# A change to a kernel

A Trainium2 kernel in raw Bass. Each change is traced through the code before it is run; then its result is given, and at the end why.

## The inputs

From the reference program:

~~~python
D_MODEL = 1024
BATCH = 1
SEQ = 256
DEPTH = 2
N_MIXERS = 2
HEAD_DIM = 64
MEM_LEN = 256
MEM_HEADS = 4
MEM_WIDTH = MEM_HEADS * HEAD_DIM
MIX_WIDTH = D_MODEL - MEM_WIDTH
CONV_WIDTH = 31
MOBA_HEADS = MIX_WIDTH // HEAD_DIM
MOBA_BLOCK = 256
MOBA_TOPK = 3
Q_CHUNK = 64
N_GROUPS = 4
EXPERTS_PER_GROUP = 8
EXPERT_TOPK = 2
D_EXPERT = 512
LN_EPS = 1e-5
DEEPNORM_ALPHA = (2 * DEPTH) ** 0.25
DEEPNORM_BETA = (8 * DEPTH) ** -0.25
N_CONV_LAYERS = (DEPTH + 1) // 2
N_MOBA_LAYERS = DEPTH // 2
ROPE_THETA = 10000.0
NORM_EPS = 1e-6
Q_BLOCK = 128
BIG = 1e9
NSA_HEADS = 8
NSA_KV_GROUPS = 2
NSA_HEADS_PER_GROUP = NSA_HEADS // NSA_KV_GROUPS
CMP_BLOCK = 32
CMP_STRIDE = 16
CMP_HIDDEN = 256
SLC_BLOCK = 64
SLC_TOPK = 16
WINDOW = 512
NSA_WIDTH = NSA_HEADS * HEAD_DIM
NSA_KV_WIDTH = NSA_KV_GROUPS * HEAD_DIM
DIFF_HEADS = 4
DIFF_QK_WIDTH = DIFF_HEADS * 2 * HEAD_DIM
DIFF_V_DIM = 2 * HEAD_DIM
DIFF_WIDTH = DIFF_HEADS * DIFF_V_DIM
SGU_CHUNK = 128
SGU_GROUPS = 4
SGU_WIDTH = 512
def setup_inputs(seed=0):
    out = dict(first_inputs(seed))
    for name, value in second_inputs(seed + 1).items():
        if name != "x":
            out[name + "_2"] = value
    return out
def setup_inputs(seed=0):
    import zlib
    import numpy as np
    out = dict(_drawn_inputs(seed))
    spreads = {}
    factors = {'conv_ln_g': 5.135,
     'conv_ln_b': 3.993,
     'b_rg': 7.473,
     'b_re': 5.455,
     'cmp_pos_k_2': 34.195,
     'cmp_pos_v_2': 3.013,
     'diff_lk1_2': 5.392,
     'diff_lk2_2': 22.432,
     'sgu_norm_2': 7.36,
     'b_merge_2': 8.0,
     'diff_subln_2': 2.715}
    for name, (base, spread) in spreads.items():
        noise = np.random.default_rng([zlib.crc32(name.encode()), seed]).standard_normal(out[name].shape)
        drawn = base * np.exp(spread * noise) if base else spread * noise
        out[name] = __import__('jax').numpy.asarray(drawn.astype(out[name].dtype))
    for name, factor in factors.items():
        out[name] = (out[name] * factor).astype(out[name].dtype)
    return out
~~~

## The kernel

This version passes the check below. Parts that the changes do not touch are left out, as marked.

~~~python
import math
import numpy as np
import concourse.bass as bass
from concourse import mybir
from collections import namedtuple
from contextlib import ExitStack
F = mybir.dt.float32
FR = mybir.dt.float32r
I32 = mybir.dt.int32
ACT = mybir.ActivationFunctionType
ALU = mybir.AluOpType
AX = mybir.AxisListType
# ... lines 13 to 46 left out
    at, cols = {}, []
    k = 0
    for name, a in c.items():
        at[name] = (k, a.shape[1])
# ... lines 51 to 54 left out
    def then_inc(self, sem, by=1):
        return self
# ... lines 57 to 61 left out
class Seq:
# ... lines 63 to 65 left out
    def put(self, *key):
        self.n += 1
        self.names[key] = self.n
        return 1
    def name(self, *key):
        self.names[key] = self.n
    def at(self, *key):
        return 0 if self.known is None else self.known[key]
    def has(self, *key):
        return self.known is not None and key in self.known
    def wait_ge(self, sem, value):
        if value > self.seen.get(id(sem), 0):
            self.e.wait_ge(sem, value)
            self.seen[id(sem)] = value
    def own(self, but=0):
        self.wait_ge(self.done, self.n - but)
# ... lines 82 to 84 left out
        self.before, slot.unit, self.freed, self.after = slot.unit, self, None, None
# ... lines 86 to 94 left out
class Piece:
    def __init__(self, k, unit, ap, hi, lo, before):
        self.k, self.unit, self.ap, self.before = k, unit, ap, before
        a, n = ap.shape[1], ap.shape[2]
        self.a = a
        self.hi, self.lo = (t[:, 0:a * n].rearrange("p (a n) -> p a n", a=a) for t in (hi, lo))
# ... lines 101 to 104 left out
        self.before, self.value, self.need, self.need_a, self.banks, self.turns = None, None, None, None, None, None
# ... lines 106 to 112 left out
def major(w, n0, n1):
    return w.rearrange("(p c) n -> p c n", p=128)[:, :, n0:n1]
def rows(w, n0, n1):
    return w.rearrange("(c p) n -> p c n", p=128)[:, :, n0:n1]
def two(a):
    return a.rearrange("p (t d) -> p t d", t=2)
def eights(a):
    return a[:, 0:2048].rearrange("p (c t) -> p c t", c=8)
def program(nc, I, out):
    const_at, const_np = constants()
    with ExitStack() as ctx:
        def sem(name):
            return ctx.enter_context(nc.semaphore(name))
        def sb(name, n, dt=F, of=ctx):
            return of.enter_context(nc.sbuf_tensor(name, [128, n], dt))
        def scope(*spec):
            with ExitStack() as s2:
                return [sb(name, n, dt, s2) for name, n, dt in spec]
        pe_done, act_done, dve_done, pool_done = (sem(x + "_done") for x in ("pe", "act", "dve", "pool"))
# ... lines 132 to 135 left out
        OVER = ("hot", "hotw", "rows", "rowsin", "g0in", "g0", "g1in", "g1", "u0in", "u0", "u1in", "u1", "silu", "gated",
                "turn", "turned", "d0in", "d0", "d1in", "d1", "y", "back", "added", "rolled", "next")
        over = {x: sem("over_" + x) for x in OVER}
        ring = [Slot(sb(f"ring{i}", UNIT)[:, :], sem(f"ring{i}_in"), sem(f"ring{i}_in2")) for i in range(4)]
        extra = [Slot(None, sem(f"extra{i}_in"), sem(f"extra{i}_in2")) for i in range(4)]
        X = two(sb("X", 2048)[:, :])
        CST = sb("CST", const_np.shape[1])
        EYE, MASK, UNSEEN = (sb(x, n, FR)[:, :] for x, n in (("EYE", 128), ("MASK", 128), ("UNSEEN", 64)))
        SM = sb("SM", 384)
        VT = sb("VT", 132)
        WR = sb("WR", 2 * 8 * 36)
        BR = sb("BR", 72)
        RB = sb("RB", 144)[:, :].rearrange("p (l k n) -> p l k n", l=2, k=2)
        GF = sb("GF", 32)[:, :].rearrange("p (l k c) -> p l k c", l=2, k=2)
        GN = sb("GN", 32)[:, :].rearrange("p (l k c) -> p l k c", l=2, k=2)
        W2 = sb("W2", 512)
        CS = sb("CS", 512)
        FLAG = sb("FLAG", 2, I32)
        NLAM = sb("NLAM", 2)[:, :]
        COS, SIN = CS[:, 0:256], CS[:, 256:512]
        ps = ctx.enter_context(nc.psum_tensor("ps", [128, 8, 512], F))
# ... lines 157 to 180 left out
        def cut(u, ap):
            pool = into["pool"]
            hi, lo, before = pool.pop(0)
            pieces.append(Piece(len(pieces), u, ap, hi, lo, before))
            pool.append((hi, lo, pieces[-1]))
            feeds[into["name"]][1] += 1
            u.freed = [(1, ("lo", pieces[-1].k))]
# ... lines 188 to 198 left out
        def wide(w, lo, hi):
            for n in range(lo, hi, 512):
                dense(major(w, n, min(n + 512, hi)), 8, min(512, hi - n))
        with ExitStack() as b1:
            GB, MK, MV = (sb(x, n, F, b1) for x, n in (("GB", 2048), ("MK", 1024), ("MV", 512)))
# ... lines 204 to 206 left out
            MIX, MOE = [], []
            for l in range(2):
                AR, XH, XL, YH, YL, *W = scope((f"ARm{l}", 11144, F), *[(f"{x}m{l}", 2048, FR) for x in ("XH", "XL", "YH", "YL")],
                                               *[(f"W{x}m{l}{i}", 2048, FR) for x in "HL" for i in range(2)])
                MIX.append((W, (eights(XH), eights(XL)), (YH, YL), AR))
# ... lines 212 to 221 left out
                            cut(u, u.ap[:, :, n:n + 256])
                    wide(w, 512, 768)
                    wide(w, 1280, 1536)
                else:
                    wide(I["moba_w_in"][0], 0, 2560)
                for n in range(0, 1024, 512):
                    dense(rows(I["w_o"][l], n, n + 512), 8, 512)
                t = scope((f"XHe{l}", 2048, FR), (f"XLe{l}", 2048, FR), (f"Ge{l}", 512, FR), (f"CTe{l}", 1024, FR),
                          (f"YHe{l}", 1024, FR), (f"YLe{l}", 1024, FR), (f"ARM{l}", 3464, F),
                          *[(f"rx{l}{i}", UNIT, F) for i in range(4)])
                for i, s in enumerate(extra):
                    s.ap, s.unit = t[7 + i][:, :], None
                k = turn[0] % 4
                slots = extra[:1] + ring[k:] + ring[:k] + extra[1:]
                MU = [[None] * 3 for _ in range(16)]
                order = [(pair, q) for pair in range(14) for q in range(3)]
                order += [(14, 0), (14, 1), (15, 0), (15, 1), (14, 2), (15, 2)]
                for n, (pair, q) in enumerate(order):
                    us = []
                    for x in range(2):
                        e = (l, (2 * pair + x) // 8, (2 * pair + x) % 8)
                        if q < 2:
                            src = major(I[("w_gate", "w_up")[q]][e], 0, 512), 8, 512
                        else:
                            src = I["w_down"][e].rearrange("(p c) n -> p c n", p=128), 4, 1024
                        u = Unit(*src, slots[0], 2 if n == 4 or n > 45 else 1)
                        if slots[0] in extra:
                            u.after = (l, extra.index(slots[0]))
                        slots.append(slots.pop(0))
                        u.freed = [(0, ("moe", l, pair, q, h)) for h in range(2)]
                        us.append(u)
                    loads.extend((u, h) for h in range(us[0].halves) for u in us)
                    MU[pair][q] = us
                _, XP = scope((f"over{l}", 5632, F), (f"XP{l}", 2048, F))
# ... lines 256 to 262 stand in the diff
        k = turn[0] % 4
        into["ring"], WORK = (ring[k:] + ring[:k])[0:3], (ring[k:] + ring[:k])[3].ap
        turn[0] = 0
        for l in range(2):
            with ExitStack() as m:
                O2 = [sb(f"{x}{l}", 3072, FR, m) for x in ("OH", "OL")]
                AB, = scope((f"AB{l}", 10752, F))
                MXH, MXL, AM = scope((f"MXH{l}", 2048, FR), (f"MXL{l}", 2048, FR), (f"AM{l}", 4608, F))
            FH, FL, AF = scope((f"FH{l}", 5632, FR), (f"FL{l}", 5632, FR), (f"AF{l}", 1536, F))
            B2.append((O2, AB, MXH, MXL, AM, FH, FL, AF))
            begin(f"in{l}", CV)
            w = I["w_in_2"][l]
            wide(w, 512, 768)
            wide(w, 0, 512)
            RAWS.append([])
            for k, n in enumerate(("cmp_k_w1_2", "cmp_v_w1_2")):
                u = unit(I[n][l].rearrange("(j p) n -> p j n", p=128), 16, 256)
                u.freed = [(0, ("cmp", l, k))]
                RAWS[l].append(u)
            wide(w, 1280, 1408)
            for lo, hi in ((768, 1280), (1304, 2840), (3352, 3864), (2840, 3352)):
                wide(w, lo, hi)
            for br in range(3):
                for h in range(2):
                    k = 1024 * br + 512 * h
                    wide(I["w_merge_2"][l], k, k + 512)
                    dense(rows(I["w_branch_%s_2" % "abc"[br]][l], 512 * h, 512 * h + 512), 4, 512)
            for n in range(0, 1024, 512):
                dense(rows(I["w_out_2"][l], n, n + 512), 8, 512)
            begin(f"ffn{l}", CV)
            for n in range(0, D_FF, 512):
                for w in ("w_ffn1_2", "w_ffn3_2"):
                    wide(I[w][l], n, min(n + 512, D_FF))
            w2 = rows(I["w_ffn2_2"][l], 0, 1024)
            for c0 in range(0, 22, 4):
# ... lines 298 to 303 left out
        def take(key, i=None):
            if i is None:
                spun[0] += 1
                i = spun[0] % 8
            last = held.get(i)
            if last is not None:
                assert a.known is None or a.has(*last) or v.has(*last), last
                if a.has(*last):
                    p.wait_ge(act_done, a.at(*last))
                if v.has(*last):
                    p.wait_ge(dve_done, v.at(*last))
            held[i], tile_in[key] = key, i
            return banks[i]
        def tile(*key):
            return banks[tile_in[key]]
# ... lines 319 to 327 left out
            while s.made < min(2 * (k + i + 1) + halves, 2 * (k + n)):
                split(pieces[s.made // 2], s.made % 2)
                s.made += 1
        def half(pc, q):
            h = pc.a // 2
            return slice(h, pc.a) if q else slice(0, h)
        def a_split(pc, q):
            cs = half(pc, q)
            landed(a, pc.unit, q)
            if pc.before:
                a.wait_ge(pe_done, p.at("piece", pc.before.k))
            a.e.activation(pc.hi[:, cs], pc.ap[:, cs], ACT.Copy).then_inc(act_done, a.put("hi", pc.k, q))
        def v_split(pc, q):
            cs = half(pc, q)
            v.wait_ge(act_done, a.at("hi", pc.k, q))
            v.e.tensor_tensor(pc.lo[:, cs], pc.ap[:, cs], pc.hi[:, cs].bitcast(F),
                              ALU.subtract).then_inc(dve_done, v.put("lo", pc.k, q))
            v.name("lo", pc.k)
        def a_next(feed, i, halves=2):
            ahead(a, a_split, feed, i, halves)
        def v_next(feed, i, halves=2):
            ahead(v, v_split, feed, i, halves)
        def p_piece(feed, i):
            return pieces[feeds[feed][0] + i]
        def p_half(pc, c):
            p.wait_ge(dve_done, v.at("lo", pc.k, 0 if c < pc.a // 2 else 1))
        def p_feat(key, pc, n0, src, nk=8, bank=None, ready=None):
            o = take(key, bank)[:, 0:256]
            for c in range(nk):
                p_half(pc, c)
                if ready:
                    p.wait_ge(dve_done, v.at(ready, c - c % 2))
                p.e.matmul(o, pc.hi[:, c, n0:n0 + 128], src[0][:, c, :], start=c == 0, stop=False)
                p.e.matmul(o, pc.hi[:, c, n0:n0 + 128], src[1][:, c, :], start=False, stop=False)
# ... lines 362 to 367 stand in the diff
                xh, xl = (s[:, c, t * 128:t * 128 + 128] for s in src)
                p_half(pc, c)
                if ready:
                    p.wait_ge(dve_done, v.at(*ready(c)))
                if between and c == cs[4]:
                    between()
                p.e.matmul(o, xh, pc.hi[:, c, :], start=first and c == cs[0], stop=False)
                p.e.matmul(o, xl, pc.hi[:, c, :], start=False, stop=False)
                m = p.e.matmul(o, xh, pc.lo[:, c, :], start=False, stop=last and c == cs[-1])
            m.then_inc(pe_done, p.put(*key))
            p.name("piece", pc.k)
        def p_transposed(tag, src, ready):
            for t in range(2):
                sv = src[:, t, :].rearrange("p (d c) -> p c d", c=8)
                ready(t)
                for c0 in (0, 4):
                    b = take((tag, t, c0))
                    for c in range(4):
                        m = p.e.transpose(b[:, c * 128:c * 128 + 128], sv[:, c0 + c, :], C("ident"))
                    m.then_inc(pe_done, p.put(tag, t, c0))
        def turned_part(dst, t, c0):
            return dst[:, c0:c0 + 4, 128 * t:128 * t + 128]
        def a_transposed(tag, dst):
            for t in range(2):
                for c0 in (0, 4):
                    pv = tile(tag, t, c0).rearrange("p (c t) -> p c t", c=4)
                    a.wait_ge(pe_done, p.at(tag, t, c0))
                    a.e.activation(turned_part(dst[0], t, c0), pv, ACT.Copy).then_inc(act_done, a.put("hi", tag, t, c0))
        def v_transposed(tag, dst):
            for t in range(2):
                for c0 in (0, 4):
                    pv = tile(tag, t, c0).rearrange("p (c t) -> p c t", c=4)
                    v.wait_ge(act_done, a.at("hi", tag, t, c0))
                    v.e.tensor_tensor(turned_part(dst[1], t, c0), pv, turned_part(dst[0], t, c0).bitcast(F),
                                      ALU.subtract).then_inc(dve_done, v.put(tag, t, c0))
# ... lines 403 to 409 left out
        def v_layer_norm(tag, t, gb, parts, src, between=None):
# ... lines 411 to 418 left out
            v.e.scalar_tensor_tensor(X[:, t, :], src[:, t, :], mv[:, 0:1], GB[:, 0, :], ALU.subtract,
# ... lines 420 to 432 left out
        def v_halves(hi, lo, x):
            v.e.tensor_copy(hi, x).then_inc(dve_done, v.put())
            v.own()
            return v.e.tensor_tensor(lo, x, hi.bitcast(F), ALU.subtract)
# ... lines 437 to 507 left out
        def a_turned(j):
            for t in range(2):
# ... lines 510 to 514 left out
                a.e.activation(j.PT[:, 0:j.heads, 0:nk, 128 * t:128 * t + 128], o,
                               ACT.Copy).then_inc(act_done, a.put("t", j.tag, t))
# ... lines 517 to 634 left out
        ms = tuple(eights(t) for t in MIX[0][2])
        def pe_memory():
# ... lines 637 to 644 left out
            for j in range(2):
                p_feat(("mk", j), pc, j * 128, ms)
# ... lines 647 to 658 left out
        def act_memory():
            a.wait_ge(cst_in, 16)
            a.e.activation(EYE, C("ident"), ACT.Copy).then_inc(act_done, a.put())
            a.e.activation(UNSEEN, C("madd"), ACT.Copy).then_inc(act_done, a.put())
            a.e.activation(MASK, C("before"), ACT.Copy, scale=NEG).then_inc(act_done, a.put("mask"))
# ... lines 664 to 667 left out
            for t in range(2):
                a.wait_ge(pe_done, p.at("mv", t))
                a.e.activation(MV[:, t, :], tile("mv", t)[:, 0:256], ACT.Copy).then_inc(act_done, a.put("mv", t))
# ... lines 671 to 721 left out
        def a_head_upper(j):
            a.wait_ge(pe_done, p.at("out", j.tag))
            a.e.activation(y_part(0, j.part)[0], tile("out", j.tag)[:, 0:256], ACT.Copy).then_inc(act_done, a.put("upper", j.tag))
        def v_head_lower(j):
            hi, lo = y_part(0, j.part)
            v.wait_ge(act_done, a.at("upper", j.tag))
            v.e.tensor_tensor(lo, tile("out", j.tag)[:, 0:256], hi.bitcast(F),
                              ALU.subtract).then_inc(dve_done, v.put("out", j.tag))
            v.name("y0", j.part)
        def v_head_out(l):
            def out(j):
                hi, lo = y_part(l, j.part)
                o = tile("out", j.tag)[:, 0:256]
                v.wait_ge(pe_done, p.at("out", j.tag))
                v_halves(hi, lo, o).then_inc(dve_done, v.put("out", j.tag))
# ... lines 737 to 760 left out
        def pe_conv():
            p.wait_ge(dve_done, v.at("x0", 1, 4))
            for s, n in enumerate(U_ORDER):
                pc = p_piece("mix0", 2 + s // 2)
                p_feat(("u", n), pc, (s % 2) * 128, MIX[0][1], bank=4 + s % 4)
# ... lines 766 to 797 left out
        def act_conv():
# ... lines 799 to 805 left out
            for s, n in enumerate(U_ORDER):
# ... lines 807 to 812 left out
                if n > 11:
                    a.wait_ge(pe_done, p.at("u", n))
                    a.e.activation(QM[0][:, n - 12, :], o, ACT.Copy, scale=SCALE).then_inc(act_done, a.put("u", n))
# ... lines 816 to 843 left out
            a_warm(ACT.Silu)
            for t in range(2):
                ts = slice(128 * t, 128 * t + 128)
                for j in range(6):
                    a.wait_ge(dve_done, v.at("normed", j // 2, t))
                    g_, b_ = VT[:, 6 + j:7 + j], VT[:, 12 + j:13 + j]
                    a.e.activation(SIL[:, j, ts], HC[:, j, ts], ACT.Silu, bias=b_,
                                   scale=g_).then_inc(act_done, a.put("conv out", j, t))
        def dve_conv():
# ... lines 853 to 866 left out
            def gated(j):
# ... lines 868 to 874 left out
            for s, n in enumerate(U_ORDER):
# ... lines 876 to 879 left out
                if 6 <= n < 12:
                    gated(n - 6)
# ... lines 882 to 897 left out
            for n, (k, j) in enumerate(taps_c):
# ... lines 899 to 902 left out
                if n == 10:
                    v.own(1)
                    v.e.tensor_tensor(HC[:, 0:2, :], HC[:, 0:2, :], bc_mid(M0, 2),
                                      ALU.subtract).then_inc(dve_done, v.put("c", 0))
# ... lines 907 to 912 left out
            v.e.tensor_tensor(HC[:, 2, :], HC[:, 2, :], M0, ALU.subtract).then_inc(dve_done, v.put("c", 2))
# ... lines 914 to 924 left out
            v.e.scalar_tensor_tensor(SD, tile("squares")[:, 0:256], 1.0 / 768, SD, ALU.mult,
                                     ALU.subtract).then_inc(dve_done, v.put("conv var"))
            v.name("squares")
            for t in range(2):
                ts = slice(128 * t, 128 * t + 128)
                v.e.tensor_tensor(HC[:, :, ts], HC[:, :, ts], bc_mid(MEAN[:, ts], 6), ALU.subtract).then_inc(dve_done, v.put())
# ... lines 931 to 936 left out
                for i in range(3):
                    hi, lo = (x[:, 512 * i:512 * i + 512].rearrange("p (j t) -> p j t", j=2)[:, :, ts] for x in MIX[0][2])
                    v.wait_ge(act_done, a.at("conv out", 2 * i + 1, t))
                    v_halves(hi, lo, SIL[:, 2 * i:2 * i + 2, ts]).then_inc(dve_done, v.put("y0", 2 * i, t))
                    v.name("y0", 2 * i + 1, t)
        def centred(j, x, ready):
            v.wait_ge(pe_done, ready)
            v.e.scalar_tensor_tensor(HC[:, j, :], x, VT[:, j:j + 1], M0, ALU.add, ALU.subtract).then_inc(dve_done, v.put("c", j))
# ... lines 945 to 955 left out
        def pe_moba():
# ... lines 957 to 960 left out
            for n in range(12):
                if n % 2 == 0:
                    pc = p_piece("mix1", n // 2)
                p_feat(("qk", n), pc, (n % 2) * 128, MIX[1][1])
# ... lines 965 to 969 left out
            for j in range(2):
                p_feat(("qm", j), pc, j * 128, MIX[1][1])
# ... lines 972 to 975 left out
        def act_moba():
# ... lines 977 to 982 left out
            for n in range(12):
                if n % 2 == 0:
                    a_next("mix1", n // 2)
                if n < 6:
                    a.wait_ge(pe_done, p.at("qk", n))
                    a.e.activation(MQ[:, n, :], tile("qk", n)[:, 0:256], ACT.Copy,
                                   scale=SCALE).then_inc(act_done, a.put("qk", n))
            for k in range(3):
                a_next("mix1", 6 + k)
                a.wait_ge(pe_done, p.at("v", k, 1))
                a.e.activation(MVV[:, 1, 256 * k:256 * k + 256], tile("v", k, 1)[:, 0:256],
                               ACT.Copy).then_inc(act_done, a.put("v", k, 1))
            a_next("mix1", 9)
            for j in range(2):
                a.wait_ge(pe_done, p.at("qm", j))
                a.e.activation(QM[1][:, j, :], tile("qm", j)[:, 0:256], ACT.Copy,
# ... lines 999 to 1027 left out
        def pe_out(l):
            ys = tuple(eights(t) for t in MIX[l][2])
# ... lines 1030 to 1057 left out
        def pe_logits(l, t):
            m = moes[l]
            b = take(("logits", l, t))
            for c in range(8):
                if c % 4 == 0:
                    p.wait_ge(act_done, a.at(f"xt{l}", t, c))
                i = p.e.matmul(b[0:36, 0:128], m.wr[:, c, :], m.XT[:, c, t * 128:t * 128 + 128], start=c == 0, stop=c == 7)
# ... lines 1065 to 1072 left out
        def act_raw(l, t):
            m, s = moes[l], small(f"sd{t}", 1)
            x = X[:, t, :]
            for c0 in (0, 4):
                a_plain(turned_part(m.XT, t, c0), tile(f"xt{l}", t, c0).rearrange("p (c t) -> p c t", c=4), f"xt{l}", t, c0)
# ... lines 1078 to 1084 left out
            a.e.activation(m.X[0][:, t, :], m.XP[t], ACT.Copy).then_inc(act_done, a.put("x halves", l, t))
# ... lines 1086 to 1123 left out
        def dve_lower(l, t):
            m = moes[l]
            v.wait_ge(act_done, a.at("x halves", l, t))
            v.e.tensor_tensor(m.X[1][:, t, :], m.XP[t], m.X[0][:, t, :].bitcast(F),
                              ALU.subtract).then_inc(dve_done, v.put("x halves", l, t))
# ... lines 1129 to 1137 left out
        for l in range(2):
# ... lines 1139 to 1149 left out
            m.XT = part(0, 2048).rearrange("p (c t) -> p c t", c=8)
            m.XG = part(0, 2048).rearrange("p (c s) -> p c s", c=8)
            m.J = part(0, 1024)
            m.H, m.HT = part(2048, 512), part(2560, 512).rearrange("p (c s) -> p c s", c=4)
# ... lines 1154 to 1193 left out
        def a_plain(dst, b, *key):
            a.wait_ge(pe_done, p.at(*key))
            a.e.activation(dst, b, ACT.Copy).then_inc(act_done, a.put(*key))
        def v_plain(dst, b, *key):
            v.wait_ge(pe_done, p.at(*key))
            v.e.tensor_copy(dst, b).then_inc(dve_done, v.put(*key))
# ... lines 1200 to 1206 left out
        def dve_route(l):
# ... lines 1208 to 1240 left out
            v.e.tensor_tensor(r.eg, lg, bc_end(r.gm, 4), ALU.subtract).then_inc(dve_done, v.put("eg", l))
# ... lines 1242 to 1247 left out
            v.e.tensor_tensor(r.m2, r.m2, r.m1, ALU.subtract).then_inc(dve_done, v.put("e2", l))
# ... lines 1249 to 1315 left out
        def dve_hot_weights(l, q):
# ... lines 1317 to 1320 left out
            v.e.tensor_tensor(m.GW.rearrange("p t (e s) -> p t e s", e=4),
                              m.G.bitcast(F).rearrange("p t (e s) -> p t e s", e=4),
# ... lines 1323 to 1365 left out
        def act_up(l, pair):
# ... lines 1367 to 1370 left out
            a.e.activation(m.H, tile("up", l, pair, 0), ACT.Silu).then_inc(act_done, a.put("up", l, pair, 0))
        def dve_up(l, pair):
# ... lines 1373 to 1375 left out
            v.e.tensor_tensor(m.H, m.H, tile("up", l, pair, 1), ALU.mult).then_inc(dve_done, v.put("up", l, pair, 1))
        def pe_turn(l, pair):
# ... lines 1378 to 1380 left out
            for c in range(4):
                i = p.e.transpose(b[:, c * 128:c * 128 + 128], m.H.rearrange("p (f c) -> p c f", c=4)[:, c, :], C("ident"))
# ... lines 1383 to 1428 left out
        def dve_down(l, pair, ns=(0, 1)):
            m = moes[l]
            for n in ns:
# ... lines 1432 to 1434 left out
                v.e.scalar_tensor_tensor(m.Y[1][:, k], tile("down", l, pair, n), weight(l, pair), m.Y[0][:, k].bitcast(F),
                                         ALU.mult, ALU.subtract).then_inc(dve_done, v.put("down", l, pair, n))
# ... lines 1437 to 1501 left out
        def dve_moe(l):
# ... lines 1503 to 1514 left out
            for t in range(2):
                v.wait_ge(act_done, a.at("scaled", l, t))
                v.e.scalar_tensor_tensor(X[:, t, :], X[:, t, :], small(f"mv{t}", 2)[:, 0:1], GB[:, 0, :], ALU.subtract,
# ... lines 1518 to 1575 left out
        def dve_angles():
# ... lines 1577 to 1579 left out
            v.e.tensor_tensor(NLAM, l4[:, :, 1], l4[:, :, 0], ALU.subtract).then_inc(dve_done, v.put())
# ... lines 1581 to 1639 left out
        def pe_over(l, some):
# ... lines 1641 to 1644 left out
            with e.If(some > 0):
                over_ready(e, l)
                for r in range(2):
                    with e.Fori(0, 32) as i:
                        step_in(p, "hotw")
                        for c in range(8):
                            for t in range(2):
                                for k in range(2):
                                    e.matmul(banks[c // 4][:, (c % 4) * 128:(c % 4) * 128 + 128],
                                             m.XC[k][:, t, c, :].bitcast(F), o.G[:, t, :], start=t == 0 and k == 0,
# ... lines 1655 to 1666 left out
                        step_in(p, "gated")
                        for c in range(4):
                            z = e.transpose(banks[5][:, c * 128:c * 128 + 128],
                                            m.H.rearrange("p (f c) -> p c f", c=4)[:, c, :], C("ident"))
# ... lines 1671 to 1685 left out
        def act_over(l, some):
# ... lines 1687 to 1692 left out
            with e.If(some > 0):
                over_ready(e, l)
                for r in range(2):
                    with e.Fori(0, 32) as i:
# ... lines 1697 to 1710 left out
                        e.activation(m.H, banks[3], ACT.Silu).then_inc(over["silu"], 1)
# ... lines 1712 to 1718 left out
        def dve_over(l, some):
# ... lines 1720 to 1727 left out
            with e.If(some > 0):
                over_ready(e, l)
                for r in range(2):
# ... lines 1731 to 1735 left out
                    with e.Fori(0, 32) as i:
# ... lines 1737 to 1749 left out
                        step_in(v, "silu")
                        e.tensor_tensor(m.H, m.H, banks[4], ALU.mult).then_inc(over["gated"], 1)
# ... lines 1752 to 1798 left out
        def a_folded(tag, l, k):
            for c0 in range(0, 8, 2):
                a.wait_ge(pe_done, p.at(tag, c0))
                for c in (c0, c0 + 1):
                    a.e.activation(XT[0][:, c, :], tile(tag, c0)[:, 256 * (c % 2):256 * (c % 2) + 256], ACT.Identity, bias=0.0,
                                   scale=GN[:, l, k, c:c + 1]).then_inc(act_done, a.put("hi", tag, c0))
        def v_folded(tag, l, k):
            for c0 in range(0, 8, 2):
                v.wait_ge(act_done, a.at("hi", tag, c0))
                for c in (c0, c0 + 1):
                    v.e.scalar_tensor_tensor(XT[1][:, c, :], tile(tag, c0)[:, 256 * (c % 2):256 * (c % 2) + 256],
                                             GN[:, l, k, c:c + 1], XT[0][:, c, :].bitcast(F), ALU.mult,
                                             ALU.subtract).then_inc(dve_done, v.put(tag, c0))
# ... lines 1812 to 1881 left out
        def o_parts(l, br):
            return tuple(t[:, 1024 * br:1024 * br + 1024].rearrange("p (c t) -> p c t", c=4) for t in B2[l][0])
        def p_rope(key, raw, i=None):
            n = raw.shape[1]
            p.e.matmul(take(key, i)[:, 0:n], C("perm"), raw, start=True, stop=True).then_inc(pe_done, p.put(*key))
        def v_rope(key, raw, dst, tmp, *name):
# ... lines 1888 to 1890 left out
            v.wait_ge(pe_done, p.at(*key))
            v.own()
            v.e.tensor_tensor(side(tmp), side(tile(*key)[:, 0:256 * n]), bc_mid(SIN, n),
                              ALU.mult).then_inc(dve_done, v.put(*key))
            v.e.tensor_tensor(side(dst), side(raw), bc_mid(COS, n), ALU.mult).then_inc(dve_done, v.put())
            v.own()
            v.e.tensor_tensor(dst, dst, tmp, ALU.add).then_inc(dve_done, v.put(*name))
        def twin(x, i):
            return x[:, 2 * i:2 * i + 2, :].rearrange("p j t -> p (j t)")
        N_NORM = ("begin", "ffn norm0")
        def pe_nsa(l):
            n, f = nsas[l], f"in{l}"
            def query(j):
                p_feat(("nq", l, j), p_piece(f, 1 + j // 2), (j % 2) * 128, XT)
# ... lines 1905 to 1913 left out
            for k in range(2):
                p_feat(("blocks", l, k), p_piece(f, 0), 128 * k, XT, ready=N_NORM[l])
# ... lines 1916 to 1923 left out
            p_feat(("gates", l), p_piece(f, 3), 0, XT)
            rope(1)
            pe_hidden_back(l, 1)
            p_feat(("keys", l, 0), p_piece(f, 4), 0, XT)
            pe_gates_back(l)
            pe_compressed_keys(l)
            p_feat(("vals", l, 0), p_piece(f, 4), 128, XT)
            keys_rope(0)
            pe_compressed_values(l)
            p_feat(("keys", l, 1), p_piece(f, 5), 0, XT)
# ... lines 1934 to 1936 left out
            p_feat(("vals", l, 1), p_piece(f, 5), 128, XT, bank=3)
# ... lines 1938 to 2029 left out
        def act_nsa(l):
            n, f = nsas[l], f"in{l}"
            def query(j):
                a.wait_ge(pe_done, p.at("nq", l, j))
                a.e.activation(n.QR[:, j, :], tile("nq", l, j)[:, 0:256], ACT.Copy,
                               scale=SCALE).then_inc(act_done, a.put("nq", l, j))
            def keys(k):
                a.wait_ge(pe_done, p.at("keys", l, k))
                a.e.activation(n.RAW[k], tile("keys", l, k)[:, 0:256], ACT.Copy).then_inc(act_done, a.put("keys", l, k))
            def hidden(k):
# ... lines 2040 to 2042 left out
                a.e.activation(n.HK, tile("hidden", l, k)[:, 0:256], ACT.Copy).then_inc(act_done, a.put("hidden", l, k))
            def vals(k):
                a.wait_ge(pe_done, p.at("vals", l, k))
                a.e.activation(n.VTT[k], tile("vals", l, k)[:, 0:256], ACT.Copy).then_inc(act_done, a.put("vals", l, k))
            def vals_back(k):
                a.wait_ge(pe_done, p.at("vals back", l, k))
                a.e.activation((n.VS, n.VW)[k], tile("vals back", l, k)[:, 0:256].rearrange("p (t d) -> p t d", t=2),
                               ACT.Copy).then_inc(act_done, a.put("vals back", l, k))
# ... lines 2051 to 2063 left out
            a.e.activation(n.GV[0:24, :], tile("gates", l)[0:24, 0:256], ACT.Copy).then_inc(act_done, a.put("gates", l))
# ... lines 2065 to 2075 left out
            for h in range(2):
                for r in range(4):
                    q0 = 32 * r
                    a.e.activation(n.VC[q0:q0 + 32, h, r // 2, (r % 2) * 64:(r % 2) * 64 + 64],
                                   tile("vc", l)[q0:q0 + 32, h * 64:h * 64 + 64],
                                   ACT.Copy).then_inc(act_done, a.put("vc", l))
# ... lines 2082 to 2103 left out
        def dve_nsa(l):
# ... lines 2105 to 2109 left out
            ended(v, *(("ffn", 0) if l else ("moe", 1)))
# ... lines 2111 to 2133 left out
            def out(j):
                if j.br == 2:
                    hi, lo = o_part(l, 0, j.j)
                    v.wait_ge(pe_done, p.at("no", l, j.j))
                    v_halves(hi, lo, tile("no", l, j.j)[:, 0:256]).then_inc(dve_done, v.put("no", l, j.j))
                elif j.j == 0:
                    v.wait_ge(pe_done, p.at("pc", l))
                    v.e.tensor_copy(n.PT, tile("pc", l).rearrange("p (g t) -> p g t", g=2)).then_inc(dve_done, v.put("pc", l))
            v_attend(n.jobs, out, lambda i: dve_diff_in(l, i), True)
        def dve_rows(l):
# ... lines 2144 to 2149 left out
            v.e.tensor_tensor(P, b, bc_end(most, 32), ALU.subtract).then_inc(dve_done, v.put("rows", l))
# ... lines 2151 to 2181 left out
        def a_blocks(l, k):
            a.wait_ge(pe_done, p.at("blocks", l, k))
            for to, x in blocks(l, k):
                a.e.activation(to, x, ACT.Copy).then_inc(act_done, a.put("blocks", l, k))
# ... lines 2186 to 2193 left out
        def a_keys(l, k, K):
# ... lines 2195 to 2197 left out
            for h in range(2):
                r = slice(64 * h, 64 * h + 64)
                a.e.activation(K[r, h, h, :], n.TMP2[r, :], ACT.Copy).then_inc(act_done, a.put("keys in", l, k))
        def pool_nsa(l):
            n = nsas[l]
            ended(g, *(("ffn", 0) if l else ("moe", 1)))
# ... lines 2204 to 2230 left out
        def pe_diff_in(l, i):
# ... lines 2232 to 2235 left out
            if i < 8:
                p_feat(("dqk", l, i), p_piece(f, DIFF + i // 2), (i % 2) * 128, XT, bank=B_FILL)
            else:
                pe_diff_values(l, 0)
        def pe_diff_values(l, k):
            for t in range(2):
                p_toks(("dv", l, k, t), p_piece(f"in{l}", DIFF + 4 + k), t, XT, bank=B_FILL + t)
        def act_diff_in(l, i):
            d, f = diffs[l], f"in{l}"
            if i < 8:
# ... lines 2246 to 2248 left out
                a.e.activation(d.RAW[i % 2], tile("dqk", l, i)[:, 0:256], ACT.Copy,
# ... lines 2250 to 2322 left out
        def pe_sgu_in(l, i):
# ... lines 2324 to 2326 left out
            for x in range(2):
                if 0 < i < 3:
                    p_toks(("sv", l, i - 1, x), p_piece(f, SGU + i - 1), x, XT, bank=B_FILL + x)
                elif i > 2:
                    p_feat(("su", l, 2 * (i - 3) + x), p_piece(f, SGU + i - 1), 128 * x, XT, bank=B_FILL + x)
# ... lines 2332 to 2371 left out
        def pe_gated(l, k):
            s = sgus[l]
            b = take(("gated", l, k))
# ... lines 2375 to 2378 left out
            i.then_inc(pe_done, p.put("gated", l, k))
        def dve_gated(l, k):
            s = sgus[l]
            S = s.S2[:, (k % 2) * 256:(k % 2) * 256 + 256]
            hi, lo = o_part(l, 2, k)
            v.wait_ge(pe_done, p.at("gated", l, k))
            v.own()
            v.e.tensor_tensor(S.rearrange("p (n t) -> p n t", n=2),
                              tile("gated", l, k)[:, 0:256].rearrange("p (n t) -> p n t", n=2),
                              bc_mid(s.BS.rearrange("p (g t) -> p g t", g=4)[:, k, :], 2),
                              ALU.add).then_inc(dve_done, v.put("gated", l, k))
# ... lines 2390 to 2393 left out
            v_halves(hi, lo, S).then_inc(dve_done, v.put("o2", l, k))
# ... lines 2395 to 2443 left out
        def dve_difference(l, k):
            d = diffs[l]
            q = slice(256 * k, 256 * k + 256)
            hi, lo = o_part(l, 1, k)
# ... lines 2448 to 2452 left out
            v_halves(hi, lo, d.R[:, q]).then_inc(dve_done, v.put("o1", l, k))
# ... lines 2454 to 2456 left out
        for l in range(2):
            m = Merge()
            _, _, MXH, MXL, AM, *_ = B2[l]
            m.hi, m.lo = MXH, MXL
            m.MX = AM[:, 0:2048].rearrange("p (c t) -> p c t", c=8)
            m.SG = WORK[:, 1024:3072].rearrange("p (s k t) -> p s k t", s=2, k=4)
# ... lines 2463 to 2466 left out
        def pe_merge(l):
            f = f"in{l}"
            for n in range(6):
                br, hf = n // 2, n % 2
                for j in range(4):
                    if j % 2 == 0:
                        pc = p_piece(f, PIECE[n][j // 2])
                    p_feat(("mg", l, n, j), pc, (j % 2) * 128, XT)
# ... lines 2475 to 2481 left out
                for j in range(4):
                    if j == 0:
                        o_ready(l, br)
                    p_feat(("mb", l, n, j), pc, j * 128, o_parts(l, br), nk=4)
# ... lines 2486 to 2488 left out
            ms_ = tuple(eights(t) for t in (m.hi, m.lo))
# ... lines 2490 to 2495 left out
            for t in range(2):
                p_folded(f"merge norm{l}", t)
            p.name("end", "merge", l)
        PIECE = [[SGU + 4 + 3 * n + q for q in range(3)] for n in range(6)] + [[SGU + 22 + n for n in range(4)]]
        def act_merge(l):
            m, f = merges[l], f"in{l}"
            for n in range(6):
                br, hf, i = n // 2, n % 2, n % 2
                for j in range(4):
# ... lines 2505 to 2514 left out
                    a.e.activation(m.SG[:, i, j, :], tile("mg", l, n, j)[:, 0:256], ACT.Sigmoid,
# ... lines 2516 to 2522 left out
            a_layer_norm(f"merge norm{l}", 0)
            a_next(f"ffn{l}", -1)
            a_layer_norm(f"merge norm{l}", 1)
            a.name("end", "merge", l)
        def dve_merge(l):
# ... lines 2528 to 2532 left out
            for n in range(6):
# ... lines 2534 to 2542 left out
                for j in range(4):
# ... lines 2544 to 2547 left out
                    if br == 0:
                        v.e.tensor_tensor(m.MX[:, c, :], b, m.SG[:, i, j, :],
                                          ALU.mult).then_inc(dve_done, v.put("mb", l, n, j))
                    else:
# ... lines 2552 to 2554 left out
                        v.e.tensor_tensor(m.MB[:, q, :], b, m.SG[:, i, j, :],
# ... lines 2556 to 2571 left out
            for n, t in WO_ORDER:
# ... lines 2573 to 2580 left out
                if n == 3:
                    v_rms(f"merge norm{l}", t, 4)
                    v_scale(f"merge norm{l}", t)
                if (n, t) == (2, 1):
                    v_next(f"ffn{l}", -1)
            v.name("end", "merge", l)
        def dve_mixed(l, c):
            m = merges[l]
            k = slice(256 * c, 256 * c + 256)
            v.wait_ge(pool_done, g.at("mixed", l, 4 + c // 4, c % 4))
            v_halves(m.hi[:, k], m.lo[:, k], m.MX[:, c, :]).then_inc(dve_done, v.put(f"mixed{l}", c))
        def pool_merge(l):
            m = merges[l]
            for n in range(2, 6):
                for j in range(4):
                    c, q = 4 * (n % 2) + j, j % 2
                    g.wait_ge(dve_done, v.at("mb", l, n, j))
                    g.own()
                    g.e.tensor_tensor(m.MX[:, c, :], m.MX[:, c, :], m.MB[:, q, :],
                                      ALU.add).then_inc(pool_done, g.put("mixed", l, n, j))
        class Ffn:
            pass
        ffns = []
        for l in range(2):
            w = Ffn()
            w.H = tuple(t[:, :].rearrange("p (c t) -> p c t", t=256) for t in B2[l][5:7])
            w.SG = B2[l][7][:, 0:1024].rearrange("p (k t) -> p k t", k=4)
            w.FV = B2[l][7][:, 1024:1536].rearrange("p (k t) -> p k t", k=2)
            ffns.append(w)
        W_DOWN = 4 * 5 + 2
        def pe_ffn(l):
            f, w = f"ffn{l}", ffns[l]
            i = 0
            for n, m in enumerate(HALVES):
                for q in ("fg", "fu"):
                    for h in range(m):
# ... lines 2617 to 2623 stand in the diff
                for c in range(2):
                    hi, lo = (x[:, 2 * i + c, t * 128:t * 128 + 128] for x in w.H)
                    wh, wl = (x[:, c, n * 512:n * 512 + 512] for x in (pc.hi, pc.lo))
                    p_half(pc, c)
                    p.wait_ge(dve_done, v.at("fh", l, 2 * i + c))
                    p.e.matmul(bs[t, n], hi, wh, start=i + c == 0, stop=False)
                    p.e.matmul(bs[t, n], lo, wh, start=False, stop=False)
                    m = p.e.matmul(bs[t, n], hi, wl, start=False, stop=i == 10 and c == 1)
                m.then_inc(pe_done, p.put("fd", l, t, n))
                p.name("piece", pc.k)
            for i in range(9):
                for t in range(2):
                    for n in range(2):
                        down(i, t, n)
            for t in range(2):
                for i, n in ((9, 0), (9, 1), (10, 0), (10, 1)) if t == 0 else ((9, 0), (10, 0), (9, 1), (10, 1)):
                    down(i, t, n)
            if l == 0:
                for t in range(2):
                    p_folded("ffn norm0", t)
            p.name("end", "ffn", l)
        def act_ffn(l):
            f, w = f"ffn{l}", ffns[l]
            if l:
                a.e.dma_start(NG1, I["final_norm_2"].partition_broadcast(128)).then_inc(gain_in, 16)
            a_folded(f"merge norm{l}", l, 1)
            i = c = 0
            for n, m in enumerate(HALVES):
# ... lines 2652 to 2671 stand in the diff
            for t in range(2):
                a_layer_norm(f"ffn norm{l}", t)
# ... lines 2674 to 2679 stand in the diff
            i = c = 0
            for n, m in enumerate(HALVES):
# ... lines 2682 to 2703 stand in the diff
                for n in range(2):
                    xs = X[:, t, n * 512:n * 512 + 512]
                    v.wait_ge(pe_done, p.at("fd", l, t, n))
                    v.own()
                    v.e.tensor_tensor(xs, xs, tile("fd", l, t, n), ALU.add).then_inc(dve_done, v.put("fd", l, t, n))
                    v_stats("stats", t, n, 2, xs)
                v_rms(f"ffn norm{l}", t, 2)
                if l == 0:
                    v_scale("ffn norm0", t)
                else:
                    dve_final(t)
# ... lines 2715 to 2720 stand in the diff
            v.e.reciprocal(r, r).then_inc(dve_done, v.put())
            v.wait_ge(gain_in, 16)
            v.own()
            v.e.scalar_tensor_tensor(X[:, t, :], X[:, t, :], r, NG1, ALU.mult, ALU.mult).then_inc(dve_done, v.put("final", t))
        def pe_all():
            pe_memory()
            pe_conv()
            pe_out(0)
            pe_moe(0)
            pe_moba()
            pe_out(1)
            pe_moe(1)
            for l in range(2):
                pe_nsa(l)
                pe_diff(l)
                pe_merge(l)
                pe_ffn(l)
        def act_gb(l):
            a.wait_ge(dve_done, v.at("tokens", l))
            landed(a, moes[l].units[15][2][1], 1)
            load_gb(I["ln2_g"][l], I["ln2_b"][l])
        def act_all():
            a_first_loads()
            act_memory()
            act_conv()
            act_out(0)
            act_moe(0)
            act_moba()
            act_out(1)
            act_moe(1)
            act_begin()
            for l in range(2):
                act_nsa(l)
                act_diff(l)
# ... lines 2755 to 2782 left out
        def sp_all():
            after = {(l, i): (f"wo{l}", 3, 1) if i else (("u", 11), ("qm", 1))[l] for l in range(2) for i in range(4)}
            for k, (u, h) in enumerate(loads):
                y_first_loads(k)
                part = u.parts[h]
                if u.before:
                    ends = u.before.freed
                    for engine, key in ends if u.halves == 1 else [ends[min(h, len(ends) - 1)]]:
                        if engine:
                            y.wait_ge(dve_done, v.at(*key))
                        else:
                            y.wait_ge(pe_done, p.at(*key))
# ... lines 2795 to 2841 left out
def kernel(**inputs):
# ... lines 2843 to 2850 left out
    out = nc.dram_tensor("out_x", (1, T, D), F, kind="ExternalOutput").ap()
# ... lines 2852 to 2854 left out
~~~

## The check

Each version is built for the chip and then run in the instruction-level simulator with its race detector on. The run must end, and the outputs must be finite and agree with the reference within bounds. A version can fail by a data race, a semaphore race, a deadlock, NaN or inf, wrong values, a read of memory that it has not written, or a refusal by the build. The simulator fills memory that was never written with NaN and refuses most reads of bytes that still belong to an earlier tile.

## Change 1, to the kernel above

~~~diff
--- before.py
+++ after.py
@@ -256,7 +256,8 @@
                 MOE.append((t, MU, two(XP[:, :])))
         CV = [sb(f"C{x}{i}", 2048, FR) for x in "HL" for i in range(2)]
         CV = [(CV[i], CV[2 + i], None) for i in range(2)]
-        XT = tuple(eights(sb(k, 2048, FR)) for k in ("XTH", "XTL"))
+        XTHL = sb("XTHL", 4096, FR)[:, :].rearrange("p (c t) -> p c t", c=8)
+        XT = XTHL[:, :, 0:256], XTHL[:, :, 256:512]
         NG1 = sb("NG1", 1024)[:, :]
         DR = sb("DR", 256)[:, :].rearrange("p (t m) -> p t m", t=2)
         B2, RAWS = [], []
@@ -362,6 +363,25 @@
                 m = p.e.matmul(o, pc.lo[:, c, n0:n0 + 128], src[0][:, c, :], start=False, stop=c == nk - 1)
             m.then_inc(pe_done, p.put(*key))
             p.name("piece", pc.k)
+        def p_wide(key, pc, n0, ready):
+            b = take(key)
+            for c in range(8):
+                p_half(pc, c)
+                p.wait_ge(dve_done, v.at(ready, c - c % 2))
+                if c:
+                    p.e.matmul(b[:, 0:256], pc.lo[:, c, n0:n0 + 128], XT[0][:, c, :], start=False, stop=False)
+                m = p.e.matmul(b, pc.hi[:, c, n0:n0 + 128], XTHL[:, c, :], start=c == 0, stop=c == 7)
+                if c == 0:
+                    p.e.matmul(b[:, 0:256], pc.lo[:, c, n0:n0 + 128], XT[0][:, c, :], start=False, stop=False)
+            m.then_inc(pe_done, p.put(*key))
+            p.name("piece", pc.k)
+        def a_second(dst, *key):
+            a.wait_ge(pe_done, p.at(*key))
+            a.e.activation(dst, tile(*key)[:, 256:512], ACT.Copy).then_inc(act_done, a.put(*key))
+        def v_joined(dst, *key):
+            v.wait_ge(act_done, a.at(*key))
+            v.own()
+            v.e.tensor_tensor(dst, tile(*key)[:, 0:256], dst, ALU.add).then_inc(dve_done, v.put(*key))
         def p_toks(key, pc, t, src, cs=range(8), ready=None, bank=None, between=None, first=True, last=True):
             o = (take(key, bank) if first else tile(*key))[:, 0:256]
             for c in cs:
@@ -2617,7 +2637,7 @@
                         pc = p_piece(f, i)
                         i += 1
                         for j in range(2):
-                            p_feat((q, l, n, 2 * h + j), pc, j * 128, XT, ready=f"merge norm{l}")
+                            p_wide((q, l, n, 2 * h + j), pc, j * 128, f"merge norm{l}")
             bs = {(t, n): take(("fd", l, t, n)) for t in range(2) for n in range(2)}
             def down(i, t, n):
                 pc = p_piece(f, W_DOWN + i)
@@ -2652,20 +2672,25 @@
                 for h in range(m):
                     a_next(f, i)
                     i += 1
-                    for j in range(2):
-                        k = 2 * h + j
-                        a.wait_ge(pe_done, p.at("fg", l, n, k))
+                    for k in (2 * h, 2 * h + 1):
                         if n:
-                            a.wait_ge(dve_done, v.at("ffn gated", l, n - 1))
-                        a.e.activation(w.SG[:, k, :], tile("fg", l, n, k)[:, 0:256],
-                                       ACT.Silu).then_inc(act_done, a.put("fg", l, n, k))
+                            a.wait_ge(dve_done, v.at("product", l, c - 1))
+                        a_second(w.SG[:, k, :], "fg", l, n, k)
+                    if h:
+                        act_silu(l, n, 0)
                 for h in range(m):
                     a_next(f, i)
                     i += 1
-                    for j in range(2):
-                        a.wait_ge(dve_done, v.at("fu", l, n, 2 * h + j))
-                        a.e.activation(w.H[0][:, c, :], w.FV[:, c % 2, :], ACT.Copy).then_inc(act_done, a.put("fh", l, c))
+                    if h == 0:
+                        act_silu(l, n, m - 1)
+                    for k in (2 * h, 2 * h + 1):
+                        if c > 1:
+                            a.wait_ge(dve_done, v.at("fh", l, c - 2))
+                        a_second(w.FV[:, c % 2, :], "fu", l, n, k)
+                        if c:
+                            act_rounded(l, c - 1)
                         c += 1
+            act_rounded(l, 21)
             a_warm(ACT.Sqrt)
             for c0 in range(0, 22, 2):
                 a_next(f, W_DOWN + c0 // 2)
@@ -2674,6 +2699,15 @@
             if l == 0:
                 a_next("in1", -1)
             a.name("end", "ffn", l)
+        def act_silu(l, n, h):
+            w = ffns[l]
+            for k in (2 * h, 2 * h + 1):
+                a.wait_ge(dve_done, v.at("fg", l, n, k))
+                a.e.activation(w.SG[:, k, :], w.SG[:, k, :], ACT.Silu).then_inc(act_done, a.put("silu", l, n, k))
+        def act_rounded(l, c):
+            w = ffns[l]
+            a.wait_ge(dve_done, v.at("product", l, c))
+            a.e.activation(w.H[0][:, c, :], w.FV[:, c % 2, :], ACT.Copy).then_inc(act_done, a.put("fh", l, c))
         def dve_ffn(l):
             f, w = f"ffn{l}", ffns[l]
             v_folded(f"merge norm{l}", l, 1)
@@ -2682,22 +2716,21 @@
                 for h in range(m):
                     v_next(f, i)
                     i += 1
+                    for k in (2 * h, 2 * h + 1):
+                        v_joined(w.SG[:, k, :], "fg", l, n, k)
                 for h in range(m):
                     v_next(f, i)
                     i += 1
-                    for j in range(2):
-                        k = 2 * h + j
-                        v.wait_ge(act_done, a.at("fg", l, n, k))
-                        v.wait_ge(pe_done, p.at("fu", l, n, k))
+                    for k in (2 * h, 2 * h + 1):
+                        fv = w.FV[:, c % 2, :]
+                        v_joined(fv, "fu", l, n, k)
+                        v.wait_ge(act_done, a.at("silu", l, n, k))
                         v.own()
-                        v.e.tensor_tensor(w.FV[:, c % 2, :], tile("fu", l, n, k)[:, 0:256], w.SG[:, k, :],
-                                          ALU.mult).then_inc(dve_done, v.put("fu", l, n, k))
-                        v.wait_ge(act_done, a.at("fh", l, c))
-                        v.own()
-                        v.e.tensor_tensor(w.H[1][:, c, :], w.FV[:, c % 2, :], w.H[0][:, c, :].bitcast(F),
-                                          ALU.subtract).then_inc(dve_done, v.put("fh", l, c))
+                        v.e.tensor_tensor(fv, fv, w.SG[:, k, :], ALU.mult).then_inc(dve_done, v.put("product", l, c))
+                        if c:
+                            dve_rest(l, c - 1)
                         c += 1
-                v.name("ffn gated", l, n)
+            dve_rest(l, 21)
             for c0 in range(0, 22, 2):
                 v_next(f, W_DOWN + c0 // 2)
             for t in range(2):
@@ -2715,6 +2748,11 @@
             v.name("end", "ffn", l)
             if l == 0:
                 v_next("in1", -1)
+        def dve_rest(l, c):
+            w = ffns[l]
+            v.wait_ge(act_done, a.at("fh", l, c))
+            v.e.tensor_tensor(w.H[1][:, c, :], w.FV[:, c % 2, :], w.H[0][:, c, :].bitcast(F),
+                              ALU.subtract).then_inc(dve_done, v.put("fh", l, c))
         def dve_final(t):
             r = small(f"sd{t}", 1)
             v.wait_ge(act_done, a.at("sd", "ffn norm1", t))
~~~

### Trace

1. Hunks in order.
 - `XTH`/`XTL` (2048 FR columns each) become one `XTHL` of 4096 columns, viewed as c=8, t=512. `XT` is its two 256-column halves.
 - New helpers are `p_wide` (a whole PSUM bank), `a_second` (bank columns 256:512 to SBUF) and `v_joined` (columns 0:256 plus that SBUF data).
 - `pe_ffn` calls `p_wide` for the `fg` and `fu` tiles.
 - `act_ffn` copies second halves into `SG` and `FV`, with Silu and rounding moved to `act_silu` and `act_rounded`.
 - `dve_ffn` gains the joins, a `product` key and `dve_rest`. The name "ffn gated" goes.

2. Layout. `XT[0][:, c, :]` is columns 512c..512c+255 of `XTHL`, and `XT[1][:, c, :]` is 512c+256..512c+511. Total space stays at 4096 columns. Printed users index `[:, c, :]` or `s[:, c, t*128:...]`, and both of these accept a chunk stride of 512. Partitions still come from dim 0. Left-out lines cannot be checked for further users of `XT`. `XTHL[:, c, :]` is 512 contiguous elements, the moving limit, and the output is 512 fp32, exactly one bank.

3. Arithmetic and written bits in `p_wide`. At c=0 the wide matmul has `start=True`, so it clears the bank's bits and writes all 512 columns. The `lo` matmul follows with `start=False` on 0:256 and adds. For c=1..6, `lo` adds to 0:256 and the wide one adds to 512. At c=7 the `lo` goes first, then wide with `stop=True`, and `m` is that wide one. Could `m` fire before a `lo`? It is the last matmul issued at c=7, and the Trainium skill (TensorE page) states that matmuls start and complete in program order. Columns 0:256 hold hi·xh + lo·xh and 256:512 hold hi·xl. The sum is the old three-term product.

4. Inputs of `p_wide`. `p.wait_ge(dve_done, v.at(ready, c - c % 2))` meets `v.put(tag, c0)` of `v_folded`. That key is put twice per pair, and the name keeps the later count, so both c of the pair are ready. `v_folded` waited for `("hi", tag, c0)` on ACT, which covers the upper half. `p_half` waits for the weight's `lo`, which waited for its `hi`.

5. PSUM release. ACT and DVE now both read each tile. Is a bank retaken early? `take` waits on `a.at(*last)` if ACT has the key and on `v.at(*last)` if DVE has it. `a_second` puts ("fg", l, n, k) on ACT and `v_joined` puts the same key on DVE, so both are awaited; likewise for `fu`. The four `fd` takes meet such keys too. Do ACT and DVE collide in one bank? `v_joined` waits `a.at(*key)`, so its read follows the ACT read. The PE writes other banks meanwhile. No conflict there.

6. `SG`. For n=0 it is written once `fg` is complete. `a_second` writes, `v_joined` waits for it and updates in place, `act_silu` waits `v.at("fg", l, n, k)`, and the product waits `a.at("silu", l, n, k)`. For n=1, c=4 at the start of the gate loop, and the wait is on product 3, the last reader of the old `SG`. For n=5, c=20 and the wait is on product 19. That replaces "ffn gated"; no printed line still reads the removed name.

7. Silu coverage. `W_DOWN = 4 * 5 + 2` and 22 chunks mean five groups with m=2 and one with m=1. With m=2, the gate trip h=1 does `act_silu(l, n, 0)`, and the first up trip does `act_silu(l, n, 1)`: k=0..3 once each. With m=1, the gate loop does none and the up trip does `act_silu(l, n, 0)`: k=0,1 once each.

8. `FV`, two slots.
 - c=0: ACT writes slot 0, DVE joins, waits for silu, calls `v.own()` and multiplies in place.
 - c=1: slot 1 is filled, then `act_rounded(0)` waits product 0. DVE multiplies 1, then `dve_rest(0)` waits `fh` 0 on ACT.
 - c=2: ACT first waits DVE `fh` 0, so both slot 0 readers have finished: the DVE read directly, the ACT read through `dve_rest`'s wait.
 - c=21: ACT waits `fh` 19. `act_rounded(20)` follows in the trip, and `act_rounded(21)` and `dve_rest(21)` come after the loops.

9. `dve_rest` has no `v.own()`. Can its `FV` read be stale? It waits on ACT `fh` c, whose producer waited on DVE product c, so the product's completion is implied by semaphores. The next product writes another slot. The Vector page's warning about same-engine read-after-write is met by that chain.

10. First use of `FV` by ACT rather than DVE. By the printed scopes, `FH`, `FL` and `AF` start where `O2` did: `AF` is 11264..12799 and `AM` is 10240..14847, so `FV` falls on AM 2048..2559, just beyond `MX`. If that is `MB` (its definition is left out), Pool reads it. `dve_mixed` waits for the Pool's last `mixed` of each chunk and then puts `mixed{l}`; the output projection consumes these before the merge norm. `v_folded` and then `fg`/`fu` matmuls follow, and ACT waits on `fu`. The order passes through DVE and PE. H writes keep their earlier position after the norm.

11. Cycles. Trip c on ACT: wait `fh` c-2, second c, wait product c-1, round c-1. On DVE: join c, product c, wait ACT `fh` c-1, rest c-1. Rest c-2 was in DVE's trip c-1 and its rounding in ACT's trip c-1, so second c can go. Product c-1 needs only second c-1 and silu. Across groups, ACT's gate loop waits product c-1 while round c-1 is still pending; DVE in that trip needs only round c-2, which has been issued. It then reaches the next joins, which need only gate copies.

12. Splitting. By the printed bound, `a_next(f, i)` goes up to piece i+1, whose buffer was last held by piece i-1. ACT has already waited for both tiles of piece i-1, so this cannot block. `v_next(f, i)` needs ACT's split, which ACT issues before the silu or copies of that trip. PE retaking eight tiles back needs joins four pieces earlier, already consumed. The final `down` waits on DVE `fh` 2i+c, which implies ACT's `H[0]`.

13. Legality. `v_joined` has one PSUM input and one SBUF input. `act_silu` is SBUF to SBUF. `H[0]` is still written as FR by ACT and `H[1]` as FR by DVE. GpSimd touches none of the new operands.

14. Weighing. The riskiest new access is ACT's overwrite of `FV[:, c % 2, :]`, closed by `a.wait_ge(dve_done, v.at("fh", l, c - 2))`. The mixed-width accumulation closes by the single start at c=0 covering all 512 columns. Remaining doubt rests on possible left-out users of `XT` and the left-out region maps. The forecast is a pass.

Verdict before the run: it passes the check (chance of passing: 86 in 100).

### Result

The version passed the check. It also gave the right result on a Trainium2 chip.

## Why change 1 passed

A near version deadlocked:

~~~text
DeadlockException: Deadlock detected!
simulate(): machine quiescent with 42 timeline(s) still parked — deadlock:
  core 0 I-13472: parked on SemWait { wait: SyncWait { sync_type: semaphore, id: 100, ant_name: Some("pe_done"), wait_mode: sem_ge_imm, wait_value: Some(1023), wait_reg: None }, receive_overhead_ns: 8 }
  core 0 I-17228: parked on SemWait { wait: SyncWait { sync_type: semaphore, id: 100, ant_name: Some("pe_done"), wait_mode: sem_ge_imm, wait_value: Some(1019), wait_reg: None }, receive_overhead_ns: 11 }
[cut]
~~~

From that version to this one:

~~~diff
--- before.py
+++ after.py
@@ -2675,5 +2675,5 @@
                     for k in (2 * h, 2 * h + 1):
                         if n:
-                            a.wait_ge(dve_done, v.at("gated", l, c - 1))
+                            a.wait_ge(dve_done, v.at("product", l, c - 1))
                         a_second(w.SG[:, k, :], "fg", l, n, k)
                     if h:
@@ -2707,5 +2707,5 @@
         def act_rounded(l, c):
             w = ffns[l]
-            a.wait_ge(dve_done, v.at("gated", l, c))
+            a.wait_ge(dve_done, v.at("product", l, c))
             a.e.activation(w.H[0][:, c, :], w.FV[:, c % 2, :], ACT.Copy).then_inc(act_done, a.put("fh", l, c))
         def dve_ffn(l):
@@ -2727,5 +2727,5 @@
                         v.wait_ge(act_done, a.at("silu", l, n, k))
                         v.own()
-                        v.e.tensor_tensor(fv, fv, w.SG[:, k, :], ALU.mult).then_inc(dve_done, v.put("gated", l, c))
+                        v.e.tensor_tensor(fv, fv, w.SG[:, k, :], ALU.mult).then_inc(dve_done, v.put("product", l, c))
                         if c:
                             dve_rest(l, c - 1)
~~~

The place that could most easily break is the naming of the new increment. `Seq.put` stores a count under a key, and a later put with the same key overwrites it. `dve_gated` already does `v.put("gated", l, k)`, and its bank comes from `take(("gated", l, k))`. When PE reuses that bank, `take` runs `p.wait_ge(dve_done, v.at(*last))`.

The near version also named the FFN product `v.put("gated", l, c)`, with c from 0 to 21, so it covers the SGU's small k. The lookup then gives the FFN's much later DVE count. PE reuses the bank before it reaches `pe_ffn`, so it waits for a product that needs PE's own `fg` and `fu` tiles. That closes a cycle.

The message prints only parked waits for `pe_done` at 1023 and 1019, which fits engines starved by a stopped PE. PE's own wait is cut, so this retake is the likely one, and left-out readers of `"gated"` may stall too. The passing version's `v.put("product", l, c)` collides with no printed DVE key.

Within the FFN, `a.wait_ge(dve_done, v.at("fh", l, c - 2))` protects the two `FV` slots, and the single start at c=0 protects the accumulation. The rule that decides the case comes from the code of `Seq` and `take`.

The trace in hindsight. The forecast was right. Steps 3, 5, 8 and 11 carry the pass: accumulation order, bank release through both engines, `FV` reuse and the absence of a cycle. The trace missed the risk that the near version shows. Step 6 looked for readers of the removed "ffn gated", but no step compared the new keys `product` and `silu` with existing keys of the same `Seq`, and step 11 assumed that each key names one increment. Step 10 rested on a guess about `MB`, and steps 2 and 14 left possible unseen users of `XT` open. The pass with the race detector, and the right result on the chip, settle those doubts for this version.

To carry over. When a change adds increments whose counts are looked up by key, compare each new key with every key that the same engine's `Seq` already holds, and include the indirect lookups made through `take`, since a later put silently moves an earlier wait.
